# A change to a kernel

A Trainium2 kernel in raw Bass. Each change is traced through the code before it is run; then its result is given, and at the end why.

## The inputs

From the reference program:

~~~python
D_MODEL = 1024
BATCH = 1
SEQ = 1024
DEPTH = 2
N_MIXERS = 2
N_HEADS = 8
HEAD_DIM = 64
V_DIM = 2 * HEAD_DIM
Q_BLOCK = 128
ROPE_THETA = 10000.0
CONV_WIDTH = 3
D_FF = 2816
RMS_EPS = 1e-5
N_ATTN_LAYERS = (DEPTH + N_MIXERS - 1) // N_MIXERS
N_CONV_LAYERS = (DEPTH + N_MIXERS - 2) // N_MIXERS
kernel_name = 'hybrid_diffattn_shortconv_encoder'
_drawn_inputs = setup_inputs
def setup_inputs(seed: int = 0) -> dict:
    key = jax.random.key(seed)
    ks = jax.random.split(key, 24)
    def nrm(k, shape, scale):
        return jax.random.normal(k, shape, dtype=jnp.float32) * scale
    NA, NC, L = N_ATTN_LAYERS, N_CONV_LAYERS, DEPTH
    x = nrm(ks[0], (BATCH, SEQ, D_MODEL), 1.0)
    positions = jnp.broadcast_to(jnp.arange(SEQ, dtype=jnp.int32), (BATCH, SEQ))
    return {
        'x': x,
        'positions': positions,
        'attn_norm_g': 1.0 + nrm(ks[1], (NA, D_MODEL), 0.02),
        'attn_w_qkv': nrm(ks[2], (NA, D_MODEL, 3 * D_MODEL), D_MODEL ** -0.5),
        'attn_lambda_q1': nrm(ks[3], (NA, HEAD_DIM), 0.1),
        'attn_lambda_k1': nrm(ks[4], (NA, HEAD_DIM), 0.1),
        'attn_lambda_q2': nrm(ks[5], (NA, HEAD_DIM), 0.1),
        'attn_lambda_k2': nrm(ks[6], (NA, HEAD_DIM), 0.1),
        'attn_subln_g': 1.0 + nrm(ks[7], (NA, V_DIM), 0.02),
        'attn_w_o': nrm(ks[8], (NA, D_MODEL, D_MODEL), D_MODEL ** -0.5),
        'conv_norm_g': 1.0 + nrm(ks[9], (NC, D_MODEL), 0.02),
        'conv_w_in': nrm(ks[10], (NC, D_MODEL, 3 * D_MODEL), D_MODEL ** -0.5),
        'conv_w': nrm(ks[11], (NC, CONV_WIDTH, D_MODEL), CONV_WIDTH ** -0.5),
        'conv_w_out': nrm(ks[12], (NC, D_MODEL, D_MODEL), D_MODEL ** -0.5),
        'ffn_norm_g': 1.0 + nrm(ks[13], (L, D_MODEL), 0.02),
        'ffn_w_up': nrm(ks[14], (L, D_MODEL, 2 * D_FF), D_MODEL ** -0.5),
        'ffn_conv_w': nrm(ks[15], (L, CONV_WIDTH, 2 * D_FF), CONV_WIDTH ** -0.5),
        'ffn_conv_b': nrm(ks[16], (L, 2 * D_FF), 0.02),
        'ffn_w_down': nrm(ks[17], (L, D_FF, D_MODEL), D_FF ** -0.5),
        'final_norm_g': 1.0 + nrm(ks[18], (D_MODEL,), 0.02),
    }
def setup_inputs(seed=0):
    import zlib
    import numpy as np
    out = dict(_drawn_inputs(seed))
    spreads = {}
    factors = {'attn_lambda_q2': 35.789,
     'attn_subln_g': 2.86,
     'conv_norm_g': 2.721,
     'ffn_norm_g': 2.842,
     'ffn_conv_b': 2.929,
     'final_norm_g': 8.422}
    for name, (base, spread) in spreads.items():
        noise = np.random.default_rng([zlib.crc32(name.encode()), seed]).standard_normal(out[name].shape)
        drawn = base * np.exp(spread * noise) if base else spread * noise
        out[name] = __import__('jax').numpy.asarray(drawn.astype(out[name].dtype))
    for name, factor in factors.items():
        out[name] = (out[name] * factor).astype(out[name].dtype)
    return out
~~~

## The kernel

This version passes the check below. Parts that the changes do not touch are left out, as marked.

~~~python
from contextlib import ExitStack
import numpy as np
import concourse.bass as bass
from concourse import mybir
F32 = mybir.dt.float32
F32R = mybir.dt.float32r
I32 = mybir.dt.int32
ALU = mybir.AluOpType
ACT = mybir.ActivationFunctionType
AX_X = mybir.AxisListType.X
P = 128
D = 1024
S = 1024
KT = D // P
HALF = 512
DFF = 2816
FT = DFF // P
HEADS = 8
HD = 64
VD = 2 * HD
QT = S // P
# ... lines 22 to 44 left out
KP = KT // 2
# ... lines 46 to 52 left out
def wait(eng, sem, value):
    if isinstance(value, int) and value <= 0:
        return
    eng.wait_ge(sem, value)
def build(nc, x_in, positions, weights, ups, params_in, consts_in, lams_in, out):
    ctx = ExitStack()
    with ctx:
        def sb(name, shape, dt=F32, stack=ctx):
            return stack.enter_context(nc.sbuf_tensor(name, shape, dt))
        def sem(name):
            return ctx.enter_context(nc.semaphore(name))
        q_dram = [nc.dram_tensor(f"q{w}_scratch", (HEADS, P, S), F32, kind="Internal").ap() for w in ("h", "l")]
        k_dram = [nc.dram_tensor(f"k{w}_scratch", (HEADS, P, S), F32, kind="Internal").ap() for w in ("h", "l")]
        v_dram = [nc.dram_tensor(f"v{w}_scratch", (HEADS, P, S), F32, kind="Internal").ap() for w in ("h", "l")]
# ... lines 67 to 77 left out
        K = 1024
        XR = (nc.sbuf_base + 63) // 64 * 64
        AR = XR + 32 * K
        ER = AR + 168 * K
        def at(name, shape, where, dt=F32):
            return nc.alloc_sbuf_tensor_at(name, shape, dt, offset=where)
        X = at("X", [P, KT, S], XR)
        XGh = at("XGh", [P, KT, S], AR, F32R)
        XGl = at("XGl", [P, KT, S], AR + 32 * K, F32R)
        cu = at("cu", [P, S + 2], AR + 64 * K)
        R = at("R", [P, S], AR + 80 * K)
        Yh = at("Yh", [P, KT, S], AR + 84 * K, F32R)
        Yl = at("Yl", [P, KT, S], AR + 116 * K, F32R)
        Xr = at("Xr", [P, 4, S], XR + 16 * K, F32R)
        sq = at("sq", [P, 2, S], AR + 152 * K)
        acc = at("acc", [P, S], AR + 160 * K)
        Wst = [at(f"Wst{t}", [P, 2, 1024], ER + 8 * K * t, F32R) for t in range(2)]
        pos_land = at("pos_land", [P, S], AR + 72 * K, I32)
        W_more = at("W_more", [P, 2, 1024], AR + 40 * K, F32R)
        Wraw_more = at("Wraw_more", [P, 1024], AR + 44 * K)
        Wraw = [at(f"Wraw{t}", [P, 1024], ER + 8 * K * t + 4 * K) for t in range(2)]
        XB = [at(f"XB{t}", [P, 2, 7, HALF], AR + 28 * K * t, F32R) for t in range(KP)]
        XBf = [at(f"XBf{t}", [P, 2, 7, HALF], AR + 28 * K * t) for t in range(KP)]
        U1 = [at(f"U1_{t}", [P, 2, 4, HALF], AR + w * K, F32R) for t, w in enumerate((152, 112))]
        U1f = [at(f"U1f_{t}", [P, 2, 4, HALF], AR + w * K) for t, w in enumerate((152, 112))]
        U2 = [at(f"U2_{t}", [P, 2, 3, HALF], AR + w * K, F32R) for t, w in enumerate((140, 128))]
        U2f = [at(f"U2f_{t}", [P, 2, 3, HALF], AR + w * K) for t, w in enumerate((140, 128))]
        rawg = at("rawg", [P, S + 2], XR + 4 * K)
        rawv = at("rawv", [P, S + 2], XR + 4 * K + 4160)
        sP1, sP5, sU2 = (at(f"sP{t}", [P, HALF], XR + 4 * K + 8320 + 2 * K * t) for t in range(3))
        Tg = at("Tg", [P, S], XR + 10 * K + 8320)
        Tv = at("Tv", [P, S], XR + 14 * K + 8320)
        FR = at("FR", [P, S], XR + 28 * K)
        S4f = at("S4f", [P, HALF], ER + 16 * K)
        U2h_first = at("U2h_first", [P, 3, HALF], ER, F32R)
        U2l_first = at("U2l_first", [P, HALF], ER + 6 * K, F32R)
        h_rest = [0, 8, 16, 24, 92] + [36 + 8 * t for t in range(7)] + [92 + 8 * t for t in range(7)]
        h_at = [[144, 152, 160] + h_rest, [116, 124, 132] + h_rest]
        Hs = [[at(f"H{l}_{t}", [P, 2, S], AR + w * K, F32R) for t, w in enumerate(h_at[l])] for l in range(2)]
        Hf = [[at(f"Hf{l}_{t}", [P, S], AR + w * K + 4 * K) for t, w in enumerate(h_at[l])] for l in range(2)]
        y_at = [(140, 144), (148, 152), (156, 160), (164, 84), (88, 92), (96, 100), (104, 108), (128, 132)]
        y_last = (3, 4, 5, 6, 0, 1, 2, 7)
        Ys = [[at(f"Y{t}_{w}", [P, S], AR + where * K, F32R) for w, where in enumerate(y_at[t])] for t in range(KT)]
        Yf = [at(f"Yf{t}", [P, S], AR + y_at[t][1] * K) for t in range(KT)]
        PS = ctx.enter_context(nc.psum_tensor("PS", [P, 4096], F32))
        ident = con[:, C_IDENT:C_IDENT + P]
        cos_r, sin_r, rot_a, rot_b, q_res, k_res, v_res = (X[:, t, :] for t in range(KT - 1))
        q_hl, k_hl, v_hl = ([Yh[:, t, :], Yl[:, t, :]] for t in range(3))
        P0 = [X[:, 0, :], X[:, 1, :]]
        P1_last = at("P1_last", [P, S], AR + 148 * K)
# ... lines 128 to 134 left out
        KK, QQ, VV = head_tiles(XGh, Xr, Yh, Yl)
        def is_first(h):
            return isinstance(h, int) and h == 0
        def is_last(h):
            return isinstance(h, int) and h == HEADS - 1
# ... lines 140 to 146 stand in the diff
        ot = osb
        dg = at("dg", [P, HALF], ER + 16 * K)[:, :]
# ... lines 149 to 155 stand in the diff
        def gcol(norm, kt):
            return par[:, C_NORM + norm * KT + kt:C_NORM + norm * KT + kt + 1]
        w_in = [sem("w_in0"), sem("w_in1")]
        w_hi, w_lo, tile_done = sem("w_hi"), sem("w_lo"), sem("tile_done")
        y_head = sem("y_head_read")
        x_in_sem = [sem(f"x_in{k}") for k in range(KT)]
        x_again = [sem(f"x_again{k}") for k in range(2)]
        x_st = [sem(f"x_stored{k}") for k in range(KT)]
        h_in = [sem(f"h_in{k}") for k in range(8)]
        par_in = sem("par_in")
        small_in, ones_set, pos_in = sem("small_in"), sem("ones_set"), sem("pos_in")
        lam_ch = sem("lam_ch")
        stored = sem("stored")
        N = [dict(x=sem(f"n{n}_x_final"), hi=sem(f"n{n}_hi"), lo=sem(f"n{n}_lo"), sq=sem(f"n{n}_sq"),
                  used=sem(f"n{n}_sq_used")) for n in range(5)]
        sum_done, sum_read, r_made, first_s3 = sem("norm_sum"), sem("norm_sum_read"), sem("norm_r"), sem("first_s3")
        G = [dict(cp=sem(f"g{l}_copied"), t=sem(f"g{l}_t_made")) for l in range(3)]
        final_out, last_half = sem("final_out"), sem("last_half")
        v_out, rot_read, rot_sum = sem("v_out"), sem("rot_read"), sem("rot_sum")
        vt_done, q_out, k_out = sem("vt_done"), sem("q_out"), sem("k_out")
        q_st, k_st, v_st = sem("q_stored"), sem("k_stored"), sem("v_stored")
        tab, sin_done = sem("rotary_tables"), sem("sin_done")
        lam_sum, lam_exp, lam_done = sem("lam_sum"), sem("lam_exp"), sem("lam_done")
        k_in, q_in, v_in = sem("k_landed"), sem("q_landed"), sem("v_landed")
        kh_made, kl_made, qh_made, ql_made = sem("kh_made"), sem("kl_made"), sem("qh_made"), sem("ql_made")
# ... lines 181 to 187 stand in the diff
        yh_made, yl_made = sem("yh_made"), sem("yl_made")
        cu_made, ct_mid, ct_made = sem("cu_made"), sem("ct_mid"), sem("ct_made")
        cy_made, cy_st, cyh, cyl = sem("cy_made"), [sem(f"cy_stored{t}") for t in range(2)], sem("cyh_made"), sem("cyl_made")
        y_in = [sem(f"y_in{t}") for t in range(KT - 2)]
        F = {k: sem(f"ffn_{k}") for k in ("a0", "a1", "b0", "b1", "sums", "hi", "lo", "mm", "out", "ev", "rn", "mid",
# ... lines 193 to 196 left out
        def load_tile(eng, n, s, cols=1024):
            wait(eng, tile_done, n - 1)
            eng.dma_start(Wraw[s][:, 0:cols], weights[bass.ds(n, 1), :, 0:cols].rearrange("a p n -> p (a n)")
                          ).then_inc(w_in[s], 16)
        def split_hi(act, n_half, s, cols=1024, more=False):
            act.wait_ge(w_in[s], 16 * (n_half + 1))
            w, raw = (W_more, Wraw_more) if more else (Wst[s], Wraw[s])
            act.activation(w[:, 0, 0:cols], raw[:, 0:cols], ACT.Copy).then_inc(w_hi, 1)
        def split_lo(pool, n, s, cols=1024, more=False):
            pool.wait_ge(w_hi, n + 1)
            w, raw = (W_more, Wraw_more) if more else (Wst[s], Wraw[s])
            pool.tensor_tensor(w[:, 1, 0:cols], raw[:, 0:cols], w[:, 0, 0:cols].bitcast(F32), ALU.subtract
# ... lines 209 to 215 left out
        def products(pe, ps, wh, wl, mh, ml, first, last):
            for w, m, begin in ((wh, mh, first), (wh, ml, False), (wl, mh, False)):
                for h in range(2):
                    ins = pe.matmul(ps[:, h * HALF:(h + 1) * HALF], w, m[:, h * HALF:(h + 1) * HALF],
                                    start=begin, stop=last and w is wl)
            return ins
        def full_job(pe, n, s, ps_slot, mh, ml, ready=None, head=False, more=False):
            pe.wait_ge(w_lo, n + 1)
            w = W_more if more else Wst[s]
            for kt in range(KT):
                if ready is not None:
                    pe.wait_ge(ready[0], kt + 1)
                    pe.wait_ge(ready[1], kt + 1)
                c = slice(kt * P, (kt + 1) * P)
                ins = products(pe, slot(ps_slot), w[:, 0, c], w[:, 1, c], mh[:, kt, :], ml[:, kt, :],
                               kt == 0, kt == KT - 1)
                if head and kt == KT - 3:
                    ins.then_inc(y_head, 1)
            ins.then_inc(tile_done, 1)
        def square_sum(pe, n):
            src = X[:, 0, :] if 0 < n < 4 else acc[:, :]
            pe.wait_ge(N[n]["used"], KT - 1)
            for h in range(2):
                ins = pe.matmul(slot(3)[:, h * HALF:(h + 1) * HALF], ones[:, :], src[:, h * HALF:(h + 1) * HALF],
                                start=True, stop=True)
            ins.then_inc(sum_done, 1)
# ... lines 242 to 246 left out
        def norm_hi(act, n, kt):
            x_ready(act, n, kt)
            act.activation(XGh[:, kt, :], X[:, kt, :], ACT.Copy, scale=gcol(n, kt)).then_inc(N[n]["hi"], 1)
        def norm_square(act, n, kt):
            x_ready(act, n, kt)
            wait(act, N[n]["used"], kt - 2)
# ... lines 253 to 258 left out
        def norm_lo(dve, n, kt):
            dve.wait_ge(N[n]["hi"], kt + 1)
            dve.scalar_tensor_tensor(out=XGl[:, kt, :], in0=X[:, kt, :], scalar=gcol(n, kt),
                                     in1=XGh[:, kt, :].bitcast(F32), op0=ALU.mult, op1=ALU.subtract
                                     ).then_inc(N[n]["lo"], 1)
        def norm_sum(eng, n, kt):
            eng.wait_ge(N[n]["sq"], kt + 1)
            wait(eng, N[n]["used"], kt - 1)
            eng.tensor_tensor(acc[:, :], acc[:, :], sq[:, kt % 2, :], ALU.add).then_inc(N[n]["used"], 1)
        def norm_factor(act, n):
# ... lines 269 to 271 left out
            act.activation(dst[:, :], slot(3), ACT.Ln, bias=epsb[:, 0:1], scale=1.0 / D).then_inc(sum_read, 1)
# ... lines 273 to 284 left out
        def run_steps(step, last):
# ... lines 286 to 288 left out
            for ii in range(QT, last + 1):
                step(HEADS - 1, ii, tail=True)
        def bank(p, role):
            b = (p % 2, 2 if p else 1, 3 if p else 4)[role]
            return PS[:, b * HALF:(b + 1) * HALF]
        def conv_ps(kind):
            return slot(2 + kind)
        def down_slot(j):
            return slot((1, 0, 2, 3)[j % 4])
# ... lines 298 to 302 left out
        def _(sp):
# ... lines 304 to 311 left out
            def whole(dram, h):
                return dram[bass.ds(h, 1)].rearrange("a p n -> p (a n)")
# ... lines 314 to 317 left out
            def load_k(h, parity):
                for c in range(2):
                    for w in range(2):
                        for half in range(2):
                            load_rows(KK[parity][w][c].bitcast(F32), half, k_dram[w], h, c, k_in)
            def load_q(h, qs):
                for c in range(2):
# ... lines 325 to 340 stand in the diff
                    sp.dma_start(whole(k_dram[w], h), k_hl[w].bitcast(F32)).then_inc(k_st, 16)
            def qkv_head(h, a):
                n = h * 3
                load_tile(sp, n + 2, a % 2)
# ... lines 345 to 378 left out
            store_k(HEADS - 2)
            for n in (T_WO, T_WO + 1):
                load_tile(sp, n, n % 2)
            store_q(HEADS - 1)
            store_k(HEADS - 1)
            sp.wait_ge(vt_done, HEADS)
            sp.wait_ge(v_st, 32)
            load_v(0, 0)
            store_v(HEADS - 1)
            def load_head(h, parity, first=False):
                if not first:
                    sp.wait_ge(s_done, 16 * (h - 1))
                sp.wait_ge(k_in, 128 * h)
                sp.wait_ge(k_st, 32 * (h + 1))
                load_k(h, parity)
                sp.wait_ge(q_in, 64 * h)
                sp.wait_ge(q_st, 32 * (h + 1))
                load_q(h, parity)
                if not first:
                    sp.wait_ge(pv_done, 2 * (h - 1))
                sp.wait_ge(v_in, 32 * h)
                sp.wait_ge(v_st, 32 * (h + 1))
                load_v(h, parity)
            sp.wait_ge(tile_done, T_WO)
            load_head(1, 1, True)
            for h in range(2, HEADS):
                load_head(h, h % 2)
            sp.wait_ge(s_done, 16 * (HEADS - 1))
            sp.wait_ge(pv_done, 2 * (HEADS - 1))
# ... lines 408 to 410 left out
            sp.wait_ge(pv_done, 2 * HEADS - 1)
# ... lines 412 to 527 left out
            for half in range(2):
                cols = slice(half * HALF, (half + 1) * HALF)
                for kt in range(KT):
                    sp.wait_ge(final_out, half * KT + kt + 1)
                    sp.dma_start(out[kt, :, cols], X[:, kt, cols]).then_inc(stored, 16)
            sp.wait_ge(stored, 16 * 2 * KT)
        @block.tensor
        def _(pe):
# ... lines 536 to 541 stand in the diff
            def qkv_pair(pair, first, heads=2):
                for a in range(heads):
                    h = pair * 2 + a
                    n = pair * 6 + a * 3
                    wait(pe, v_out, h)
                    full_job(pe, n, a, 0, XGh, XGl, (N[0]["hi"], N[0]["lo"]) if first and a == 0 else None)
                    wait(pe, rot_read, 2 * h - 1)
                    full_job(pe, n + 1, (a + 1) % 2, 1, XGh, XGl)
                    if first and a == 0:
                        square_sum(pe, 0)
                    wait(pe, rot_read, 2 * h)
                    full_job(pe, n + 2, a, 2, XGh, XGl)
                    if first and a == 0:
# ... lines 555 to 568 left out
            def scores(i, c):
                h, q, parity = i // QT, i % QT, i // QT % 2
# ... lines 571 to 573 left out
                wait(pe, e_done, 2 * i + c - 1)
                for half in range(2):
                    cols = slice(half * HALF, (half + 1) * HALF)
                    qs = QQ[q_set(h, parity)][c][:, q * P:(q + 1) * P]
                    pe.matmul(slot(c)[:, cols], qs, KK[parity][0][c][:, cols], start=True, stop=False)
                    ins = pe.matmul(slot(c)[:, cols], qs, KK[parity][1][c][:, cols], start=False, stop=True)
                ins.then_inc(s_done, 1)
# ... lines 581 to 586 stand in the diff
            def values(h, u, g, t, parity):
                if t == 0:
                    pe.wait_ge(al_made, 4 * u + 4)
                    wait(pe, o_copied, u)
# ... lines 591 to 602 stand in the diff
                pe.matmul(slot(3)[:, HALF:S], ones[:, :], osq, start=True, stop=True).then_inc(ss_done, 1)
            ahead = {0: (0, (0, 1)), 1: (0, (2, 3)), 5: (0, (4, 5, 6)), 6: (1, (0, 1, 2)), 7: (1, (3, 4, 5, 6))}
            def dense_ahead(a, kts):
                pe.wait_ge(w_lo, T_WO + a + 1)
                pe.wait_ge(e_done, 2 * HEADS * QT)
                for kt in kts:
                    pe.wait_ge(yh_made, 2 * kt + 2)
                    pe.wait_ge(yl_made, 2 * kt + 2)
                    c = slice(kt * P, (kt + 1) * P)
                    ins = products(pe, slot(a), Wst[a][:, 0, c], Wst[a][:, 1, c], Yh[:, kt, :], Yl[:, kt, :],
                                   kt == 0, kt == KT - 1)
                if kt == KT - 1:
                    ins.then_inc(tile_done, 1)
            def step(h, ii, tail=False):
                i = h * QT + ii
                if not tail:
                    scores(i, 1)
                if i == 0:
                    v_transpose(HEADS - 1)
# ... lines 622 to 627 stand in the diff
                    if lagged(h, q, tail):
                        values(h + q // QT, h * 2 + q // 4, q // 4 % 2, 2 * (lag - 6) + half, (h + q // QT) % 2)
                if lagged(h, ii - 2, tail):
                    transposes(i - 2, (ii - 2) % QT)
# ... lines 632 to 654 left out
            def up_weight(g, p, o, kp):
                s, c = u_set(g, p), slice(kp * P, (kp + 1) * P)
# ... lines 657 to 661 left out
            def up_product(g, p, o, kps):
                role = (0, 2, 0, 1, 0, 2, 0)[o]
                ps = bank(p, role)
                for kp in kps:
# ... lines 666 to 670 left out
                    ins = pe.matmul(ps, wl, bh, start=False, stop=kp == KP - 1, skip_group_check=True)
                return ins
            def up(g):
# ... lines 674 to 691 left out
                def half_pair(p):
# ... lines 693 to 695 left out
                    wait(pe, f["ev"], nth(g, "ev", 4 * p - 4))
# ... lines 697 to 717 left out
            def down(g, base):
                f = F
                def job(j, tiles, first, last):
# ... lines 721 to 723 left out
                    for t in tiles:
                        if m < 2:
                            pe.wait_ge(f["hl"], nth(g, "hl", t + 1))
                        k = slice((t - f0) * P, (t - f0 + 1) * P)
                        ins = products(pe, down_slot(j), Wst[s][:, 0, k], Wst[s][:, 1, k], Hs[g // 2][t][:, 0, :],
                                       Hs[g // 2][t][:, 1, :], t == f0, t == f1 - 1)
                        if g == 0 and j == len(CHUNKS) * KT - 1 and t == f0 + 2:
                            ins.then_inc(y_head, 1)
                    return ins
# ... lines 733 to 741 left out
                for j in range(2, len(CHUNKS) * KT):
                    pe.wait_ge(w_lo, base + j + 1)
                    if j < 20:
                        wait(pe, f["add"], nth(g, "add", j - 3))
# ... lines 746 to 751 left out
            def conv_out():
                def job(j, tiles, first, last):
                    s = (T_COUT + j) % 2
                    for t in tiles:
                        if j < 2:
                            pe.wait_ge(cyl, t + 1)
                        k = slice(t * P, (t + 1) * P)
                        ins = products(pe, down_slot(j), Wst[s][:, 0, k], Wst[s][:, 1, k], Ys[t][0][:, :], Ys[t][1][:, :],
                                       first and t == tiles[0], last and t == tiles[-1])
                        if j == KT - 1 and t == y_last[3]:
                            ins.then_inc(y_head, 1)
                    return ins
# ... lines 764 to 771 left out
                for j in range(2, KT):
                    pe.wait_ge(w_lo, T_COUT + j + 1)
                    wait(pe, N[3]["x"], j - 3)
                    job(j, y_last, True, True).then_inc(tile_done, 1)
            def square_half(half):
                cols = slice(half * HALF, (half + 1) * HALF)
                pe.wait_ge(N[4]["used"], KT - 1 + half)
                pe.matmul(slot(1)[:, cols], ones[:, :], acc[:, cols], start=True, stop=True).then_inc(sum_done, 1)
            def last_down(j, tiles):
                f0, s = tiles[0], (T_D1 + j) % 2
                for half in range(2):
                    cols = slice(half * HALF, (half + 1) * HALF)
                    for t in tiles:
                        k = slice((t - f0) * P, (t - f0 + 1) * P)
                        for w, m in ((0, 0), (0, 1), (1, 0)):
                            ins = pe.matmul(down_slot(j)[:, cols], Wst[s][:, w, k], Hs[1][t][:, m, cols],
# ... lines 788 to 790 left out
                    ins.then_inc((last_half, tile_done)[half], 1)
# ... lines 792 to 799 left out
        def _(act):
# ... lines 801 to 810 left out
                norm_square(act, 0, kt)
            def q_hi(h):
                act.wait_ge(q_out, h + 1)
                wait(act, q_st, h * 32)
                act.activation(q_hl[0], q_res, ACT.Copy, scale=-SCALE).then_inc(qh_made, 1)
# ... lines 816 to 822 stand in the diff
                act.activation(k_hl[0], k_res, ACT.Copy).then_inc(kh_made, 1)
            def qkv_pair(pair, first, heads=2):
                for a in range(heads):
                    h = pair * 2 + a
                    for j in range(3):
# ... lines 828 to 833 left out
                        if first and c == 0:
                            norm_factor(act, 0)
                        if first and c == 1:
# ... lines 837 to 854 left out
            def step(h, ii, tail=False):
                i = h * QT + ii
                if not tail:
                    act.wait_ge(nb_done, 2 * i + 1)
                    wait(act, a_done, i - 1)
                    act.activation(P0[ii % 2], slot(0), ACT.Exp, bias=nb[:, 2 * (ii % 2):2 * (ii % 2) + 1],
                                   scale=-1.0, accum_out=rsum[:, 0, ii:ii + 1]).then_inc(e_done, 1)
                if lagged(h, ii - 2, tail):
                    q = (ii - 2) % QT
# ... lines 864 to 871 stand in the diff
                    act.activation(P1[i % 3], slot(1), ACT.Exp, bias=nb[:, 2 * (ii % 2) + 1:2 * (ii % 2) + 2],
                                   scale=-1.0, accum_out=rsum[:, 1, ii:ii + 1]).then_inc(e_done, 1)
                if i == 0:
                    v_hi(HEADS - 1)
                    w_hi_static(T_WO + 1)
                if on(h, ii - 11, tail):
                    u = h * 2 + (ii - 11) // 4
                    act.wait_ge(ss_done, u + 1)
                    act.activation(z, slot(3)[:, HALF:S], ACT.Ln, scale=EPS).then_inc(ln_done, 1)
                    act.wait_ge(ln_done, u + 1)
                    act.activation(z, z, ACT.Exp, scale=-0.5).then_inc(z_done, 1)
                if on(h, ii - 9, tail):
                    u = h * 2 + (ii - 9) // 4
                    act.wait_ge(pv_done, u + 1)
                    wait(act, o_scaled, u)
                    act.activation(osq, slot(3)[:, 0:HALF], ACT.Square, scale=(VD * EPS) ** -0.5).then_inc(o_sq, 1)
                    wait(act, yl_made, u)
                    act.activation(osb, slot(3)[:, 0:HALF], ACT.Copy, scale=lam[:, 5:6]).then_inc(o_copied, 1)
                if on(h, ii - 12, tail):
                    u = h * 2 + (ii - 12) // 4
                    act.wait_ge(o_scaled, u + 1)
                    act.activation(Yh[:, u // 2, u % 2 * HALF:(u % 2 + 1) * HALF], ot, ACT.Copy
# ... lines 894 to 896 left out
            def copied(g, p, role, mm, dst, ev):
                act.wait_ge(F["mm"], nth(g, "mm", 7 * p + mm))
                wait(act, F["ev"], nth(g, "ev", 4 * (p - 1) + ev))
                act.activation(dst[:, :], bank(p, role), ACT.Copy).then_inc(F["out"], 1)
            def spread(g, kt, between=None):
# ... lines 902 to 908 left out
                act.activation(dst, X[:, kt, :].rearrange("p (a n) -> p a n", a=2), ACT.Copy, scale=gcol(n, kt)
                               ).then_inc(G[g]["cp"], 1)
                if between is not None:
                    w_hi_static(between)
                if kt % 2 == 0:
                    act.wait_ge(G[g]["t"], 5 * i + 2)
                    act.activation(XB[i][:, 0, 0:2, :], XBf[i][:, 1, 0:2, :], ACT.Copy).then_inc(N[n]["hi"], 1)
                else:
                    act.wait_ge(G[g]["t"], 5 * i + (3 if kt == KT - 1 else 5))
                    if kt < KT - 1:
                        act.activation(XB[i][:, 0, 2:7, :], XBf[i][:, 1, 2:7, :], ACT.Copy).then_inc(N[n]["hi"], 1)
                    else:
                        act.activation(XB[i][:, 0, 2:4, :], XBf[i][:, 1, 2:4, :], ACT.Copy).then_inc(N[n]["hi"], 1)
# ... lines 922 to 925 left out
                        act.activation(XB[i][:, 0, 4:7, :], XBf[i][:, 1, 4:7, :], ACT.Copy).then_inc(N[n]["hi"], 1)
# ... lines 927 to 929 left out
            def up_hi(g, p, part):
                f, s = F, u_set(g, p)
                if part == 0:
                    act.wait_ge(f["sums"], nth(g, "sums", 4 * p + 2))
                    act.activation(U1[s][:, 0, :, :], U1f[s][:, 1, :, :], ACT.Copy).then_inc(f["hi"], 1)
                else:
                    act.wait_ge(f["sums"], nth(g, "sums", 4 * p + 4))
                    act.activation(U2[s][:, 0, :, :], U2f[s][:, 1, :, :], ACT.Copy).then_inc(f["hi"], 1)
            def first_hi(g):
# ... lines 939 to 941 left out
                act.activation(U2h_first[:, 0, :], U2f[s][:, 1, 1, :], ACT.Copy)
                act.activation(U2h_first[:, 1, :], S4f[:, :], ACT.Copy)
                act.activation(U2h_first[:, 2, :], U2f[s][:, 1, 2, :], ACT.Copy).then_inc(f["hi"], 1)
# ... lines 945 to 957 left out
            def ffn(g, base):
                f, n, l = F, g + 1, g // 2
                def middle(p, kind):
                    act.wait_ge(f["rn"], nth(g, "rn", 2 * p + kind + 1))
                    wait(act, f["h"], nth(g, "h", p))
# ... lines 963 to 968 left out
                def h_hi(t):
                    act.wait_ge(h_in[t % 8], 16 * (l * len(range(t % 8, FT, 8)) + t // 8 + 1))
                    act.activation(Hs[l][t][:, 0, :], Hf[l][t][:, :], ACT.Copy).then_inc(f["hh"], 1)
# ... lines 972 to 1011 left out
            def conv():
                f, g = F, CONV
                def middle(p):
                    act.wait_ge(cu_made, p // 3 * 2 + p % 3 + 1)
                    wait(act, cy_made, p // 3 * 2)
                    act.activation(conv_ps(p % 3), rawg[:, 1:S + 1], ACT.Copy, scale=conv_col(p // 3 * 2 + p % 3, 1)
                                   ).then_inc(ct_mid, 1)
                def y_hi(t):
# ... lines 1020 to 1025 left out
                    act.activation(Ys[t][0][:, :], src[:, :], ACT.Copy).then_inc(cyh, 1)
# ... lines 1027 to 1056 left out
            def last_square(half):
                cols = slice(half * HALF, (half + 1) * HALF)
                act.wait_ge(N[4]["x"], KT + half)
                act.wait_ge(N[4]["used"], KT - 3)
                act.activation(sq[:, 1, cols], X[:, KT - 1, cols], ACT.Square).then_inc(N[4]["sq"], 1)
            def last_factor(half):
                cols = slice(half * HALF, (half + 1) * HALF)
                act.wait_ge(sum_done, 5 + half)
                act.activation(R[:, cols], slot(1)[:, cols], ACT.Ln, bias=epsb[:, 0:1], scale=1.0 / D
                               ).then_inc(sum_read, 1)
                act.wait_ge(sum_read, 5 + half)
                act.activation(R[:, cols], R[:, cols], ACT.Exp, scale=-0.5).then_inc(r_made, 1)
# ... lines 1069 to 1073 left out
        def _(dve):
# ... lines 1075 to 1081 left out
            def value_out(h, done):
                dve.wait_ge(tile_done, done)
                wait(dve, vt_done, h)
                dve.tensor_tensor(v_res, slot(0), R[:, :], ALU.mult).then_inc(v_out, 1)
            def tabled(count, ins):
                ins.then_inc(tab, 1)
# ... lines 1088 to 1114 left out
            dve.scalar_tensor_tensor(out=lam[:, 4:5], in0=lam[:, 3:4], scalar=-LAMBDA_INIT, in1=lam[:, 2:3],
                                     op0=ALU.add, op1=ALU.subtract).then_inc(lam_done, 1)
# ... lines 1117 to 1119 left out
            def rotate(n_done, n_rot, ps_slot, res, out_sem, before, count):
                dve.wait_ge(tile_done, n_done)
                wait(dve, before, count)
                dve.tensor_tensor(rot_a, slot(ps_slot), cos_r, ALU.mult).then_inc(rot_sum, 1)
                for q in range(4):
                    o, i = slice(32 * q, 32 * q + 32), slice(32 * (q ^ 1), 32 * (q ^ 1) + 32)
                    ins = dve.tensor_tensor(rot_b[o], slot(ps_slot)[i], sin_r[o], ALU.mult)
                ins.then_inc(rot_read, 1)
                dve.wait_ge(rot_sum, n_rot)
                dve.wait_ge(rot_read, n_rot)
                dve.tensor_tensor(res, rot_a, rot_b, ALU.add).then_inc(out_sem, 1)
            def q_lo(h):
                dve.wait_ge(qh_made, h + 1)
# ... lines 1133 to 1140 stand in the diff
            def qkv_head(h):
                if not is_first(h):
                    value_out(h, 3 * h + 1)
                rotate(3 * h + 2, 2 * h + 1, 1, q_res, q_out, kl_made, h)
# ... lines 1145 to 1157 left out
            def minimum(i, ii, c):
                b = 2 * (ii % 2) + c
                dve.wait_ge(s_done, 2 * i + c + 1)
                dve.tensor_reduce(nb[:, b:b + 1], slot(c), axis=AX_X, op=ALU.min).then_inc(nb_done, 1)
            def step(h, ii, tail=False):
# ... lines 1163 to 1165 left out
                if lagged(h, ii - 1, tail):
                    dve.wait_ge(e_done, 2 * i)
                    wait(dve, co_done, 2 * i - 2)
# ... lines 1169 to 1175 left out
                    dve.wait_ge(co_done, 2 * i)
                    dve.scalar_tensor_tensor(out=P1[(i - 1) % 3], in0=P1[(i - 1) % 3], scalar=coef[:, 3:4],
                                             in1=P0[q % 2], op0=ALU.mult, op1=ALU.add).then_inc(a_done, 1)
# ... lines 1179 to 1186 stand in the diff
                dve.tensor_tensor(X[:, kt, :], ps, X[:, kt, :], ALU.add).then_inc(N[norm]["x"], 1)
                if norm < 4 and kt:
                    norm_lo(dve, norm, kt - 1)
                elif norm == 4 and kt > 1:
                    norm_sum(dve, norm, kt - 1)
            def operands(g, kt):
# ... lines 1193 to 1195 left out
                def lo(a, b, count):
                    dve.wait_ge(N[n]["hi"], count)
                    dve.tensor_tensor(XB[i][:, 1, a:b, :], XBf[i][:, 1, a:b, :], XB[i][:, 0, a:b, :].bitcast(F32),
                                      ALU.subtract).then_inc(N[n]["lo"], 1)
                dve.wait_ge(G[g]["cp"], kt + 1)
                if kt % 2 == 0:
                    for j in (O_T2, O_T1):
                        dve.tensor_tensor(o(j), o(O_T3), o(O_B11), ALU.subtract).then_inc(made, 1)
# ... lines 1204 to 1206 left out
                else:
                    dve.wait_ge(made, 5 * i + 2)
                    dve.tensor_tensor(o(O_T2), o(O_B22), o(O_T2), ALU.subtract).then_inc(made, 1)
                    dve.tensor_tensor(o(O_T3), o(O_B22), o(O_T3), ALU.subtract).then_inc(made, 1)
                    dve.wait_ge(made, 5 * i + 3)
                    dve.tensor_tensor(o(O_T4), o(O_B21), o(O_T2), ALU.subtract).then_inc(made, 1)
# ... lines 1213 to 1218 left out
            def x_add(g, kt):
# ... lines 1220 to 1222 left out
                ps = down_slot(kt) if g else slot(kt % 2)
# ... lines 1224 to 1229 left out
            lower, upper = slice(1, HALF + 1), slice(HALF + 1, S + 1)
            def pads(g):
                dve.wait_ge(N[g + 1]["used"], KT - 4)
                for t in (rawg, rawv):
                    dve.memset(t[:, 0:1], 0.0)
                    ins = dve.memset(t[:, S + 1:S + 2], 0.0)
                ins.then_inc(F["pad"], 1)
# ... lines 1237 to 1249 left out
            def c21(g, p):
# ... lines 1251 to 1253 left out
                dve.tensor_tensor(rawv[:, lower], bank(p, 0), FR[:, 0:HALF], ALU.mult).then_inc(F["ev"], 1)
            def normed(g, p):
                dve.wait_ge(F["ev"], nth(g, "ev", 4 * p + 3))
                dve.tensor_tensor(rawg[:, 1:S + 1], rawg[:, 1:S + 1], FR[:, :], ALU.mult).then_inc(F["rn"], 1)
                dve.tensor_tensor(rawv[:, upper], rawv[:, upper], FR[:, HALF:S], ALU.mult).then_inc(F["rn"], 1)
            dve.wait_ge(x_again[0], 16)
            dve.wait_ge(x_again[1], 16)
            def ffn(g, base):
# ... lines 1262 to 1279 left out
                def h_lo(t):
                    dve.wait_ge(f["hh"], nth(g, "hh", t + 1))
                    dve.tensor_tensor(Hs[l][t][:, 1, :], Hf[l][t][:, :], Hs[l][t][:, 0, :].bitcast(F32), ALU.subtract
# ... lines 1283 to 1317 left out
            def conv():
# ... lines 1319 to 1334 left out
                def outputs(p):
# ... lines 1336 to 1338 left out
                    for t, (dst, raw) in enumerate(((Tv, rawg), (Tg, rawv))):
                        dve.wait_ge(F["rn"], nth(g, "rn", 2 * p + t + 1))
                        wait(dve, cy_st[t], 16 * k)
# ... lines 1342 to 1369 left out
            def last_add(half):
                cols = slice(half * HALF, (half + 1) * HALF)
# ... lines 1372 to 1374 left out
            def last_sum(half):
                cols = slice(half * HALF, (half + 1) * HALF)
                dve.wait_ge(N[4]["sq"], KT + half)
                dve.wait_ge(N[4]["used"], KT - 2)
                dve.tensor_tensor(acc[:, cols], acc[:, cols], sq[:, 1, cols], ALU.add).then_inc(N[4]["used"], 1)
            def final(half, kt):
                cols = slice(half * HALF, (half + 1) * HALF)
# ... lines 1382 to 1396 left out
        def _(pool):
# ... lines 1398 to 1403 left out
            def step(h, ii, tail=False):
                i = h * QT + ii
                if lagged(h, ii - 1, tail):
# ... lines 1407 to 1410 left out
                    wait(pool, a_done, i - 1)
                    pool.tensor_tensor(coef[:, 3:4], coef[:, 1:2], rsum[:, 0, q:q + 1], ALU.mult).then_inc(co_done, 1)
                    wait(pool, dg_done, (i - 1) // 4 - 1)
                    pool.tensor_tensor(s0sq[:, q:q + 1], rsum[:, 0, q:q + 1], rsum[:, 0, q:q + 1], ALU.mult
                                       ).then_inc(s0sq_done, 1)
                if ii < QT:
                    wait(pool, a_done, i)
                if on(h, ii - 7, tail):
# ... lines 1419 to 1421 left out
                    wait(pool, sqd_done, u)
# ... lines 1423 to 1430 left out
                if on(h, ii - 13, tail):
                    u = h * 2 + (ii - 13) // 4
                    cols = slice(u % 2 * HALF, (u % 2 + 1) * HALF)
# ... lines 1434 to 1482 left out
            def square_add(g, kt):
                n = g + 1
                pool.wait_ge(N[n]["sq"], kt + 1)
                wait(pool, N[n]["used"], kt - 1)
# ... lines 1487 to 1549 left out
def kernel(x, positions, attn_norm_g, attn_w_qkv, attn_lambda_q1, attn_lambda_k1, attn_lambda_q2, attn_lambda_k2,
# ... lines 1551 to 1574 left out
    ins = {
# ... lines 1576 to 1587 left out
~~~

## The check

Each version is built for the chip and then run in the instruction-level simulator with its race detector on. The run must end, and the outputs must be finite and agree with the reference within bounds. A version can fail by a data race, a semaphore race, a deadlock, NaN or inf, wrong values, a read of memory that it has not written, or a refusal by the build. The simulator fills memory that was never written with NaN and refuses most reads of bytes that still belong to an earlier tile.

## Change 1, to the kernel above

~~~diff
--- before.py
+++ after.py
@@ -140,7 +140,11 @@
         def q_set(h, parity):
             return 2 if h == 0 else parity
         At = at("At", [P, 68, HALF], AR + 32 * K, F32R)
+        At_whole = at("At_whole", [P, 68, HALF], AR + 32 * K)
+        v_whole = at("v_whole", [P, S], AR + (84 + 8) * K)
         A_HI, A_LO = (0, 8), (16, 60)
+        SPLIT_T = KT - 2
+        split_cols, whole_cols = slice(0, SPLIT_T * P), slice(SPLIT_T * P, S)
         on_q = at("on_q", [P, 2, HALF], AR + 80 * K)
         osq, osb = on_q[:, 0, :], on_q[:, 1, :]
         z = osq
@@ -149,7 +153,12 @@
         ident4 = ident.rearrange("p (a n) -> p a n", a=1).to_broadcast([P, 4, P])
         def a_tile(where, q):
             b = where[q // 4]
-            return At[:, b:b + 8, q % 4 * P:(q % 4 + 1) * P]
+            return At[:, b:b + SPLIT_T, q % 4 * P:(q % 4 + 1) * P]
+        def a_whole_tile(q):
+            b = A_HI[q // 4]
+            return At_whole[:, b + SPLIT_T:b + KT, q % 4 * P:(q % 4 + 1) * P]
+        def by_tiles(cols):
+            return slot(2)[:, cols].rearrange("p (t n) -> p t n", n=P)
         lams = cu[:, 0:4 * HD]
         def slot(s):
             return PS[:, s * 1024:(s + 1) * 1024]
@@ -181,7 +190,7 @@
         vh_made, vl_made = sem("vh_made"), sem("vl_made")
         s_done, nb_done, e_done = sem("s_done"), sem("nb_done"), sem("e_done")
         inv_done, co_done, a_done, t_done = sem("inverse_done"), sem("coef_done"), sem("a_done"), sem("t_done")
-        ah_made, al_made = sem("ah_made"), sem("al_made")
+        ah_made, al_made, a_whole = sem("ah_made"), sem("al_made"), sem("a_whole_made")
         s0sq_done, dg_done, sqd_done = sem("s0sq_done"), sem("dg_done"), sem("squares_and_eps")
         pv_done, o_copied, o_sq, ss_done = sem("pv_done"), sem("o_copied"), sem("o_squared"), sem("ss_done")
         ln_done, z_done, o_scaled = sem("ln_done"), sem("z_done"), sem("o_scaled")
@@ -325,16 +334,19 @@
                     for w in range(2):
                         load_rows(QQ[qs][c].bitcast(F32), w, q_dram[w], h, c, q_in)
             def load_v(h, parity):
-                for w in range(2):
-                    sp.dma_start(VV[parity][w].bitcast(F32), whole(v_dram[w], h)).then_inc(v_in, 16)
+                sp.dma_start(VV[parity][0].bitcast(F32), whole(v_dram[0], h)).then_inc(v_in, 16)
+                sp.dma_start(VV[parity][1][:, split_cols].bitcast(F32), whole(v_dram[1], h)[:, split_cols]
+                             ).then_inc(v_in, 16)
             def store_q(h):
                 sp.wait_ge(ql_made, h + 1)
                 for w in range(2):
                     sp.dma_start(whole(q_dram[w], h), q_hl[w].bitcast(F32)).then_inc(q_st, 16)
             def store_v(h):
                 sp.wait_ge(vl_made, h + 1)
-                for w in range(2):
-                    sp.dma_start(whole(v_dram[w], h), v_hl[w].bitcast(F32)).then_inc(v_st, 16)
+                sp.wait_ge(vh_made, 2 * h + 2)
+                sp.dma_start(whole(v_dram[0], h), v_hl[0].bitcast(F32)).then_inc(v_st, 16)
+                sp.dma_start(whole(v_dram[1], h)[:, split_cols], v_hl[1][:, split_cols].bitcast(F32)
+                             ).then_inc(v_st, 16)
             def store_k(h):
                 sp.wait_ge(kl_made, h + 1)
                 for w in range(2):
@@ -536,6 +548,7 @@
             def v_transpose(h):
                 pe.wait_ge(v_out, h + 1)
                 wait(pe, vl_made, h)
+                wait(pe, vh_made, 2 * h)
                 for t in range(KT):
                     ins = pe.transpose(slot(3)[:, t * P:(t + 1) * P], v_res[:, t * P:(t + 1) * P], ident)
                 ins.then_inc(vt_done, 1)
@@ -581,6 +594,7 @@
             def transposes(i, q):
                 pe.wait_ge(a_done, i + 1)
                 wait(pe, al_made, i)
+                wait(pe, a_whole, i)
                 for t in range(KT):
                     ins = pe.transpose(slot(2)[:, t * P:(t + 1) * P], P1[i % 3][:, t * P:(t + 1) * P], ident)
                 ins.then_inc(t_done, 1)
@@ -591,12 +605,16 @@
                     if g == 0:
                         pe.wait_ge(v_in, 32 * (h + 1))
                 c = slice(t * P, (t + 1) * P)
-                for w, m in ((0, A_HI), (0, A_LO), (1, A_HI)):
-                    first, last = t == 0 and w == 0 and m is A_HI, t == KT - 1 and w == 1
-                    ins = pe.matmul(slot(3)[:, 0:HALF], VV[parity][w][:, c], At[:, m[g] + t, :],
-                                    start=first, stop=last)
-                if t == KT - 1:
-                    ins.then_inc(pv_done, 1)
+                if t < SPLIT_T:
+                    for w, m in ((0, A_HI), (0, A_LO), (1, A_HI)):
+                        pe.matmul(slot(3)[:, 0:HALF], VV[parity][w][:, c], At[:, m[g] + t, :],
+                                  start=t == 0 and w == 0 and m is A_HI, stop=False)
+                else:
+                    pe.wait_ge(a_whole, 4 * u + 4)
+                    ins = pe.matmul(slot(3)[:, 0:HALF], VV[parity][0][:, c].bitcast(F32),
+                                    At_whole[:, A_HI[g] + t, :], start=False, stop=t == KT - 1)
+                    if t == KT - 1:
+                        ins.then_inc(pv_done, 1)
             def subln_sum(u):
                 pe.wait_ge(sqd_done, u + 1)
                 wait(pe, ln_done, u)
@@ -622,6 +640,7 @@
                 if i == 2:
                     pe.wait_ge(rot_read, 2 * HEADS)
                     pe.wait_ge(vl_made, HEADS)
+                    pe.wait_ge(vh_made, 2 * HEADS)
                 def values_of(half):
                     lag = 6 + (ii - 6) % 4
                     q = ii - lag
@@ -816,7 +835,9 @@
             def v_hi(h):
                 act.wait_ge(vt_done, h + 1)
                 wait(act, v_st, h * 32)
-                act.activation(v_hl[0], slot(3), ACT.Copy).then_inc(vh_made, 1)
+                act.activation(v_hl[0][:, split_cols], slot(3)[:, split_cols], ACT.Copy).then_inc(vh_made, 1)
+                act.activation(v_whole[:, whole_cols], slot(3)[:, whole_cols], ACT.Copy
+                               ).then_inc(vh_made, 1)
             def k_hi(h):
                 act.wait_ge(k_out, h + 1)
                 wait(act, k_st, h * 32)
@@ -864,8 +885,8 @@
                     act.wait_ge(t_done, i - 1)
                     if q % 4 == 0:
                         wait(act, pv_done, h * 2 + (ii - 2) // 4 - 1)
-                    act.activation(a_tile(A_HI, q), slot(2).rearrange("p (t n) -> p t n", n=P), ACT.Copy
-                                   ).then_inc(ah_made, 1)
+                    act.activation(a_tile(A_HI, q), by_tiles(split_cols), ACT.Copy).then_inc(ah_made, 1)
+                    act.activation(a_whole_tile(q), by_tiles(whole_cols), ACT.Copy).then_inc(a_whole, 1)
                 if not tail:
                     act.wait_ge(nb_done, 2 * i + 2)
                     wait(act, t_done, i - 2)
@@ -1133,8 +1154,9 @@
                 dve.scalar_tensor_tensor(out=q_hl[1], in0=q_res, scalar=-SCALE, in1=q_hl[0].bitcast(F32),
                                          op0=ALU.mult, op1=ALU.subtract).then_inc(ql_made, 1)
             def v_lo(h):
-                dve.wait_ge(vh_made, h + 1)
-                dve.tensor_tensor(v_hl[1], slot(3), v_hl[0].bitcast(F32), ALU.subtract).then_inc(vl_made, 1)
+                dve.wait_ge(vh_made, 2 * h + 1)
+                dve.tensor_tensor(v_hl[1][:, split_cols], slot(3)[:, split_cols], v_hl[0][:, split_cols].bitcast(F32),
+                                  ALU.subtract).then_inc(vl_made, 1)
             def k_lo(h):
                 dve.wait_ge(kh_made, h + 1)
                 dve.tensor_tensor(k_hl[1], k_res, k_hl[0].bitcast(F32), ALU.subtract).then_inc(kl_made, 1)
@@ -1179,8 +1201,8 @@
                 if lagged(h, ii - 2, tail):
                     q = (ii - 2) % QT
                     dve.wait_ge(ah_made, i - 1)
-                    dve.tensor_tensor(a_tile(A_LO, q), slot(2).rearrange("p (t n) -> p t n", n=P),
-                                      a_tile(A_HI, q).bitcast(F32), ALU.subtract).then_inc(al_made, 1)
+                    dve.tensor_tensor(a_tile(A_LO, q), by_tiles(split_cols), a_tile(A_HI, q).bitcast(F32),
+                                      ALU.subtract).then_inc(al_made, 1)
             run_steps(step, 9)
             def add_and_norm(kt, ps, jobs, norm):
                 dve.wait_ge(tile_done, jobs)
~~~

### Trace

1. The hunks, in order.
 - Names: `At_whole` is an F32 view at AR+32K, the base of `At`. `v_whole` is at AR+92K. `SPLIT_T`=6, so `split_cols`=0:768 and `whole_cols`=768:1024.
 - Tile helpers: `a_tile` shrinks to 6 rows, `a_whole_tile` gives 2 rows, and `by_tiles` slices slot(2).
 - Semaphores: `a_whole` is new.
 - SP: `load_v`/`store_v` move only columns 0:768 of the low part. `store_v` also waits for `vh_made` 2h+2.
 - PE: `v_transpose`, `transposes`, and `step` at i==2 gain waits. `values` uses one F32 product for t=6,7.
 - ACT: `v_hi` and the A copy are each split in two.
 - DVE: `v_lo` and the A low part are narrowed to 768 columns.

2. Do the new views name the right bytes? `Yh` starts at AR+84K and a row of 1024 F32 is 4K. `v_hl[0]` is `Yh[:, 2, :]`, at 84+8=92K, which is exactly `v_whole`. `At_whole` has the base, shape and element size of `At`. For g=0 the tail rows are 6,7, and for g=1 they are 14,15. `values` reads `At_whole[:, A_HI[g] + t, :]` with t=6,7, the same rows. Each is written by `a_whole_tile(q)` for its 128 columns, so four tiles fill 512. Written before read, under the same name.

3. Shapes. `by_tiles(split_cols)` gives [P,6,128] against `At[:, b:b+6, 128 columns]`. `by_tiles(whole_cols)` gives [P,2,128] against the two-row view. `slot` is defined after `by_tiles` but before any call. PSUM is only read here, and the ACT and DVE outputs are in SBUF.

4. V through DRAM. The high part is stored and loaded whole, including the unrounded tail. The low part's tail is neither stored nor loaded. Is it read? `VV[parity][1]` enters only under `t < SPLIT_T`, whose greatest column is 767. No stale byte is touched. `v_in` and `v_st` still gain 2×16=32 per head, so `32 * (h + 1)` holds for h=0, 3 and 7.

5. Counts of `vh_made`: head h raises it from 2h to 2h+2, all on ACT, whose queue is strict FIFO.
 - `v_lo(0)` waits for 1, after the rounded 768 columns. `v_lo(7)` waits for 15.
 - `store_v(0)` waits for 2 and `store_v(7)` for 16, so the whole tail has been written.
 - `v_transpose(1)` waits for `vl_made` 1 and `vh_made` 2, so both readers of slot(3) have finished before PE overwrites it.
 - The next `v_hi` waits for `v_st` h*32. That store followed both `vl_made` and `vh_made`, so overwriting `v_hl[0]` is ordered.
 
 Other waits in omitted lines cannot be judged.

6. Could `values` at u=0 overwrite slot(3) while V of head 7 is still being read? At i==2 PE waits for `vl_made` 8 and `vh_made` 16. ACT runs `v_hi(HEADS - 1)` at i==0 and needs no later PE work. PE's `v_transpose(HEADS - 1)` is also at i==0. No cycle appears.

7. A tiles. Tile i raises `ah_made`, then `a_whole`, to i+1. In step i=2, ACT and DVE handle tile 0, and DVE waits for `ah_made` 1. `transposes(1)` waits for `al_made` 1 and `a_whole` 1, and `transposes(63)` waits for 63. Slot(2) is therefore not overwritten while either engine reads it.

8. Does PE read the tail in time? `values` first waits for `al_made` 4u+4 at t==0, then for `a_whole` 4u+4 at t=6,7. For u=0 that is 4, after tiles 0 to 3. For u=15 it is 64, the final count. These copies depend on transposes that the `al_made` wait already required, so the extra wait does not deadlock.

9. Reuse of an A group. Before tile q%4==0 of u=2, ACT waits for `pv_done` 1. That increment sits on the t==7 product, and matmuls complete in program order, so the F32 reads of group 0 are covered. Both ACT writes follow that wait.

10. The accumulation group. t=0 opens with `start` true on the first product, and all others have it false. t=5 does not stop, and t=7 does. All target slot(3)[:,0:HALF], bank 6. The last two have both operands F32: `VV...bitcast(F32)` [128,128] and `At_whole` [128,512]. `square_sum` already runs a 512-column product from the F32 `acc`. `first_mm` clears once and later products add. Numerically the tail takes a full F32 product in place of three split products, and V's high part is now unrounded there, so dropping the low term is right.

11. PSUM banks, examined separately from addresses. Slot(2) is banks 4,5 and slot(3) is banks 6,7. After the first A copy, DVE may read slot(2)[0:768], including 512:768 in bank 5, while ACT reads 768:1024 in the same bank. `ah_made` does not cover the second ACT copy. `v_lo` against the second `v_hi` does the same in bank 7. Before the change, one ACT read finished before the DVE read. The Trainium skill's PSUM page says that ScalarE and VectorE reads of one bank and quadrant at once do collide on the chip, even at disjoint columns. This is a real hardware hazard. The accesses are both reads of disjoint bytes, so no value depends on their order. Whether the check reports a read against a read is not settled by any printed line.

12. Remaining places. SP's V reload still waits for `pv_done`, whose last product includes the F32 reads. Later users of slot(2) follow PE's own `a_whole` waits. One more semaphore is a small addition.

13. Weighing. Data ordering, counts and numerics close. The riskiest new access is ACT's tail read of banks 5 and 7 beside DVE. Overwriting is closed by `wait(pe, a_whole, i)` and `wait(pe, vh_made, 2 * h)`, but the read-read bank overlap stays open. A pass is the somewhat likelier forecast, and a bank conflict report is the main alternative.

Verdict before the run: it passes the check (chance of passing: 60 in 100).

### Result

The version failed with a data race.

~~~text
PsumBankConflict: PSUM bank conflict (core 0): DVE READ(PS) and the earlier Activation READ(PS) both use PSUM bank 7, partitions 0-31, and nothing orders them: the earlier instruction is Activation instruction #29 and engine DVE is only synchronized with Activation instructions through #28.
Prior Instruction I-12318 : ACT Activation out=[dt.float32@v_whole_208_set+768:[[1024, 128], [1, 256]]] in=[dt.float32@PS_set+3840:[[4096, 128], [1, 256]], 0, 1, 0] func=ActivationFunctionType.Copy  update:S[vh_made]++1
Current Instruction I-14837 : DVE TensorTensor wait:S[vh_made]>=1 out=[dt.float32r@Yl_55_set+2048:[[8192, 128], [1, 768]]] in=[dt.float32@PS_set+3072:[[4096, 128], [1, 768]], dt.float32@Yh_54_set+2048:[[8192, 128], [1, 768]]] op=AluOpType.subtract  update:S[vl_made]++1
~~~

## Why change 1 failed

Another version passed the same check. Against the failing version:

~~~diff
--- before.py
+++ after.py
@@ -344,7 +344,8 @@
             def store_v(h):
                 sp.wait_ge(vl_made, h + 1)
                 sp.wait_ge(vh_made, 2 * h + 2)
-                sp.dma_start(whole(v_dram[0], h), v_hl[0].bitcast(F32)).then_inc(v_st, 16)
+                sp.dma_start(whole(v_dram[0], h)[:, split_cols], v_hl[0][:, split_cols].bitcast(F32)).then_inc(v_st, 16)
+                sp.dma_start(whole(v_dram[0], h)[:, whole_cols], v_whole[:, whole_cols]).then_inc(v_st, 16)
                 sp.dma_start(whole(v_dram[1], h)[:, split_cols], v_hl[1][:, split_cols].bitcast(F32)
                              ).then_inc(v_st, 16)
             def store_k(h):
@@ -394,7 +395,7 @@
             store_q(HEADS - 1)
             store_k(HEADS - 1)
             sp.wait_ge(vt_done, HEADS)
-            sp.wait_ge(v_st, 32)
+            sp.wait_ge(v_st, 48)
             load_v(0, 0)
             store_v(HEADS - 1)
             def load_head(h, parity, first=False):
@@ -409,7 +410,7 @@
                 if not first:
                     sp.wait_ge(pv_done, 2 * (h - 1))
                 sp.wait_ge(v_in, 32 * h)
-                sp.wait_ge(v_st, 32 * (h + 1))
+                sp.wait_ge(v_st, 48 * (h + 1))
                 load_v(h, parity)
             sp.wait_ge(tile_done, T_WO)
             load_head(1, 1, True)
@@ -834,7 +835,7 @@
                 act.activation(q_hl[0], q_res, ACT.Copy, scale=-SCALE).then_inc(qh_made, 1)
             def v_hi(h):
                 act.wait_ge(vt_done, h + 1)
-                wait(act, v_st, h * 32)
+                wait(act, v_st, h * 48)
                 act.activation(v_hl[0][:, split_cols], slot(3)[:, split_cols], ACT.Copy).then_inc(vh_made, 1)
                 act.activation(v_whole[:, whole_cols], slot(3)[:, whole_cols], ACT.Copy
                                ).then_inc(vh_made, 1)
@@ -1154,7 +1155,7 @@
                 dve.scalar_tensor_tensor(out=q_hl[1], in0=q_res, scalar=-SCALE, in1=q_hl[0].bitcast(F32),
                                          op0=ALU.mult, op1=ALU.subtract).then_inc(ql_made, 1)
             def v_lo(h):
-                dve.wait_ge(vh_made, 2 * h + 1)
+                dve.wait_ge(vh_made, 2 * h + 2)
                 dve.tensor_tensor(v_hl[1][:, split_cols], slot(3)[:, split_cols], v_hl[0][:, split_cols].bitcast(F32),
                                   ALU.subtract).then_inc(vl_made, 1)
             def k_lo(h):
@@ -1201,6 +1202,7 @@
                 if lagged(h, ii - 2, tail):
                     q = (ii - 2) % QT
                     dve.wait_ge(ah_made, i - 1)
+                    dve.wait_ge(a_whole, i - 1)
                     dve.tensor_tensor(a_tile(A_LO, q), by_tiles(split_cols), a_tile(A_HI, q).bitcast(F32),
                                       ALU.subtract).then_inc(al_made, 1)
             run_steps(step, 9)
~~~

`v_lo` waited for `2 * h + 1`, which is only the first of the two ACT copies in `v_hi`. For head 0 that is the printed `S[vh_made]>=1`. The second copy, I-12318, reads `slot(3)[:, whole_cols]`, PS columns 3840 to 4095. DVE's I-14837 reads columns 3072 to 3839. With 512 columns a bank, bank 7 is 3584 to 4095, so both touch it on partitions 0-31 although their bytes are disjoint. The awaited increment comes from ACT #28, and the tail copy is #29, which nothing orders against DVE.

`dve.wait_ge(vh_made, 2 * h + 2)` removes the pair by real order: both copies have completed before DVE reads. The same pattern in slot(2), where bank 5 is columns 2560 to 3071, is closed by `dve.wait_ge(a_whole, i - 1)`. The store split and the counts of 48 do not bear on this message.

The rule is in the message and in the Trainium skill's PSUM page: two engines on one bank and quadrant at once collide, reads against reads included. The page reports `PSUM_COLLISION` and mostly wrong data for colliding readers, so a chip would be harmed whenever the two reads overlap (not run).

The trace in hindsight. Step 11 found the pair, then discounted it. "Whether the check reports a read against a read is not settled by any printed line" was treated as grounds for a pass, although the step had itself cited the skill's rule and called the pair "a real hardware hazard". Its "no value depends on their order" is false for the chip: that page measures wrong data for colliding readers at disjoint columns.

Step 5 recorded "`v_lo(0)` waits for 1, after the rounded 768 columns" and did not look at the tail copy behind it beside `v_lo`'s read. Columns 3584 to 3839 and 3840 to 4095 show one bank. Step 7 likewise let `ah_made` 1 stand for tile 0, with the `a_whole` copy unordered against DVE. Step 13 ranked a certain lack of order below doubt about the checker. The counts themselves recount correctly.

To carry over. When one PSUM read is split at a column that is not a 512-column bank boundary, check that another engine reading either part waits for every piece that touches the same bank and quadrant. Disjoint columns and read-only access do not excuse the missing wait.
